# A change to a kernel

A Trainium2 kernel in Tile. Each change is traced through the code before it is run; then its result is given, and at the end why.

## The inputs

From the reference program:

~~~python
D_MODEL = 1024
BATCH = 1
SEQ = 512
DEPTH = 2
N_A_LAYERS = DEPTH // 2
N_B_LAYERS = DEPTH - N_A_LAYERS
RMS_EPS = 1e-6
RET_HEADS = D_MODEL // 256
RET_QK_DIM = D_MODEL // RET_HEADS
RET_V_DIM = 2 * D_MODEL // RET_HEADS
RET_IN_WIDTH = 6 * D_MODEL
RET_CHUNK = 128
RET_ROT_BASE = 10000.0
GN_EPS = 1e-6
ATT_HEADS = 16
ATT_HEAD_DIM = D_MODEL // ATT_HEADS
DIL_GROUPS = ((128, 1), (512, 4), (2048, 16))
N_GROUPS = 3
ATT_BLOCK = 128
ROPE_THETA = 500000.0
ROPE_DIMS = ATT_HEAD_DIM // 4
Q_WIDTH = N_GROUPS * ATT_HEADS * ATT_HEAD_DIM
D_FF = 2816
CONV_WIDTH = 3
kernel_name = "yoco_retention_dilated_attn_convffn"
_drawn_inputs = setup_inputs
def setup_inputs(seed: int = 0) -> dict:
    key = jax.random.key(seed)
    ks = jax.random.split(key, 17)
    f32 = jnp.float32
    def nrm(k, shape, fan_in):
        return jax.random.normal(k, shape, f32) * (fan_in ** -0.5)
    def gain(k, shape):
        return 1.0 + 0.02 * jax.random.normal(k, shape, f32)
    return {
        "x": jax.random.normal(ks[0], (BATCH, SEQ, D_MODEL), f32),
        "ret_w_in": nrm(ks[1], (N_A_LAYERS, D_MODEL, RET_IN_WIDTH), D_MODEL),
        "ret_w_out": nrm(ks[2], (N_A_LAYERS, RET_HEADS * RET_V_DIM, D_MODEL), RET_HEADS * RET_V_DIM),
        "ret_gn_gain": gain(ks[3], (N_A_LAYERS, RET_HEADS * RET_V_DIM)),
        "kv_norm": gain(ks[4], (D_MODEL,)),
        "att_w_kv": nrm(ks[5], (D_MODEL, 2 * Q_WIDTH), D_MODEL),
        "att_w_q": nrm(ks[6], (N_B_LAYERS, D_MODEL, Q_WIDTH), D_MODEL),
        "att_w_o": nrm(ks[7], (N_B_LAYERS, ATT_HEADS * ATT_HEAD_DIM, D_MODEL), ATT_HEADS * ATT_HEAD_DIM),
        "norm_mix_pre": gain(ks[8], (DEPTH, D_MODEL)),
        "norm_mix_post": gain(ks[9], (DEPTH, D_MODEL)),
        "norm_ffn_pre": gain(ks[10], (DEPTH, D_MODEL)),
        "norm_ffn_post": gain(ks[11], (DEPTH, D_MODEL)),
        "ffn_w_up": nrm(ks[12], (DEPTH, D_MODEL, 2 * D_FF), D_MODEL),
        "ffn_conv_w": nrm(ks[13], (DEPTH, CONV_WIDTH, D_FF), CONV_WIDTH),
        "ffn_conv_b": 0.02 * jax.random.normal(ks[14], (DEPTH, D_FF), f32),
        "ffn_w_down": nrm(ks[15], (DEPTH, D_FF, D_MODEL), D_FF),
    }
def setup_inputs(seed=0):
    import zlib
    import numpy as np
    out = dict(_drawn_inputs(seed))
    spreads = {}
    factors = {'ret_gn_gain': 2.715, 'kv_norm': 14.56, 'norm_ffn_post': 3.268, 'ffn_conv_b': 3.209}
    for name, (base, spread) in spreads.items():
        noise = np.random.default_rng([zlib.crc32(name.encode()), seed]).standard_normal(out[name].shape)
        drawn = base * np.exp(spread * noise) if base else spread * noise
        out[name] = __import__('jax').numpy.asarray(drawn.astype(out[name].dtype))
    for name, factor in factors.items():
        out[name] = (out[name] * factor).astype(out[name].dtype)
    return out
~~~

## The kernel

This version passes the check below. Lines that stand in the diff are not repeated here, as marked.

~~~python
# ... lines 1 to 4 stand in the diff
from concourse import mybir
from concourse._compat import with_exitstack
F32 = mybir.dt.float32
F32R = mybir.dt.float32r
BF16 = mybir.dt.bfloat16
AF = mybir.ActivationFunctionType
ALU = mybir.AluOpType
PSUM = bass.MemoryType.PSUM
P = 128
SEQ = 512
D = 1024
NB = SEQ // P
KT = D // P
RET_HEADS = 4
HEADS = 16
HD = 64
FF = 2816
FT = FF // P
EPS = 1e-6
NEG = -1e30
def _tables():
    f32 = np.float32
    tok = np.arange(SEQ)
    inv = (f32(1.0) / np.power(f32(10000.0), np.linspace(0.0, 1.0, 128, dtype=f32), dtype=f32)).astype(f32)
    ang = (inv[:, None] * tok.astype(f32)[None, :]).astype(f32).astype(np.float64)
    rot = np.stack([np.cos(ang), np.sin(ang)], axis=1)
    lg = np.log((1.0 - 2.0 ** (-5.0 - np.arange(RET_HEADS))).astype(f32)).astype(f32).astype(np.float64)
    diff = tok[None, :] - tok[:P, None]
    dec = np.where(diff[None] >= 0, np.exp(np.maximum(diff, 0)[None] * lg[:, None, None]), 0.0) / 16.0
    q, k = np.arange(P)[:, None], np.arange(2 * P)[None, :]
    dist = q + P - k
    m1 = np.where((dist >= 0) & (dist <= P), 0.0, NEG)
    k = k[:, :P]
    m2 = np.where(k <= q, 0.0, NEG)
    m3 = np.where((k <= q) & (k % 4 == q % 4), 0.0, NEG)
    mask = np.concatenate([m1, m2, m3], axis=1)
    inv = np.power(f32(500000.0), -np.arange(0, 16, 2).astype(f32) / f32(16.0), dtype=f32)
    ang = (inv[:, None] * tok.astype(f32)[None, :]).astype(f32).astype(np.float64)
    rope = np.zeros((P, 2, SEQ))
    rope[:, 0] = 1.0
    for h in (0, HD):
        rope[h : h + 8, 0] = rope[h + 8 : h + 16, 0] = np.cos(ang)
        rope[h : h + 8, 1] = -np.sin(ang)
# ... lines 48 to 56 stand in the diff
    small = ctx.enter_context(tc.tile_pool(name="small", bufs=6))
    ps = ctx.enter_context(tc.tile_pool(name="ps", bufs=2, space=PSUM))
    x = [const.tile([P, D], F32, name=f"x{b}", tag=f"x{b}") for b in range(NB)]
    m = [const.tile([P, D], F32, name=f"m{b}", tag=f"m{b}") for b in range(NB)]
    hi = const.tile([P, KT, SEQ], F32R, name="hT_hi")
    lo = const.tile([P, KT, SEQ], F32R, name="hT_lo")
    ident = const.tile([P, P], F32, name="ident")
    nc.sync.dma_start(out=x[0], in_=a["x"][0:P, :])
    nc.sync.dma_start(out=ident, in_=a["ident"])
    nhalf = const.tile([P, 1], F32, name="nhalf")
    nc.gpsimd.memset(nhalf, -0.5)
    blk = lambda b: slice(b * P, (b + 1) * P)
    half = lambda c: slice(c * 512, (c + 1) * 512)
    cols = [const.tile([P, P], F32, name=f"cols{l}", tag=f"cols{l}") for l in range(2)]
    def load_cols(l):
        rows = small.tile([P, P], F32, name="rows", tag="rows", bufs=1)
        nc.sync.dma_start(out=rows[0:66, :], in_=a["ffn_conv_w"][l].rearrange("i (f p) -> (i f) p", p=P))
        nc.sync.dma_start(out=rows[66:88, :], in_=a["ffn_conv_b"][l].rearrange("(f p) -> f p", p=P))
        n = 88
        if l == 0:
            nc.sync.dma_start(out=rows[88:104, :], in_=a["ret_gn_gain"][0].rearrange("(f p) -> f p", p=P))
            nc.sync.dma_start(out=rows[104:112, :], in_=a["kv_norm"].rearrange("(f p) -> f p", p=P))
            nc.sync.dma_start(out=rows[112:120, :], in_=a["norm_mix_pre"][1].rearrange("(f p) -> f p", p=P))
            n = 120
        pt = ps.tile([P, 512], F32, name="pt", tag="tr")
        nc.tensor.transpose(out=pt[:, 0:n], in_=rows[0:n, :], identity=ident[0:n, 0:n])
        nc.vector.tensor_copy(out=cols[l][:, 0:n], in_=pt[:, 0:n])
    def gain_rows(row):
        t = norm.tile([P, D], F32, name="gain", tag="gain", bufs=2)
        nc.sync.dma_start(out=t, in_=row.partition_broadcast(P))
        return t
    def unit(src, gain=None):
        raw = wts.tile([P, D], F32, name="raw", tag="raw", bufs=RAW)
        lo = wts.tile([P, D], F32R, name="wlo", tag="wlo", bufs=WB)
        hi = wts.tile([P, D], F32R, name="whi", tag="whi", bufs=WB)
        dst = raw if len(src.shape) == 2 else raw.rearrange("p (k n) -> p k n", n=src.shape[2])
        nc.sync.dma_start(out=dst, in_=src)
        if gain is not None:
            nc.gpsimd.tensor_mul(out=dst, in0=dst, in1=gain.unsqueeze(2).broadcast_to(list(src.shape)))
# ... lines 96 to 102 stand in the diff
        return unit(src, gain)
    def split(src, hi, lo, scale=None):
        if scale is None:
            nc.scalar.copy(out=hi, in_=src)
            nc.vector.tensor_sub(out=lo, in0=src, in1=hi.bitcast(F32))
        else:
            nc.scalar.activation(hi, src, AF.Copy, scale=scale)
            nc.vector.scalar_tensor_tensor(
                out=lo, in0=src, scalar=scale, in1=hi.bitcast(F32), op0=ALU.mult, op1=ALU.subtract
            )
    def mm3(o, l, r, start, stop):
        nc.tensor.matmul(o, lhsT=l[0], rhs=r[0], start=start, stop=False)
        nc.tensor.matmul(o, lhsT=l[0], rhs=r[1], start=False, stop=False)
        nc.tensor.matmul(o, lhsT=l[1], rhs=r[0], start=False, stop=stop)
    def rstd(v, tag):
        r = small.tile([P, 1], F32, name="r_" + tag, tag="r_" + tag)
        nc.gpsimd.tensor_tensor(out=r, in0=v, in1=nhalf, op=ALU.pow)
        return r
    def squares(t, ss, c):
        junk = norm.tile([P, 512], BF16, name="junk", tag="junk", bufs=1)
        nc.scalar.activation(junk, t[:, half(c)], AF.Square, scale=D**-0.5, accum_out=ss[:, c : c + 1])
    def rms(ss):
        v = small.tile([P, 1], F32, name="v_rms", tag="v_rms")
        nc.gpsimd.tensor_scalar(
            out=v, in0=ss[:, 0:1], scalar1=ss[:, 1:2], scalar2=EPS, op0=ALU.add, op1=ALU.add
        )
        return rstd(v, "rms")
    def prenorm(b, gain):
        ss = small.tile([P, 2], F32, name="ss", tag="ss")
# ... lines 132 to 176 stand in the diff
            rot = tmp.tile([P, 2, SEQ], F32, name="rot", bufs=1)
            def proj_rows(n0, evac, by_block=False):
                pm = [ps.tile([P, 512], F32, name="pm", tag="mm", bufs=4) for _ in range(NB)]
                def part(u, w, b):
                    for j in range(2):
# ... lines 182 to 211 stand in the diff
                    nc.vector.tensor_mul(out=u[1 - i], in0=p[i], in1=rot[:, 1, :])
# ... lines 213 to 231 stand in the diff
                for kb in range(NB):
                    n = SEQ - kb * P
                    s = ps.tile([P, 512], F32, name="s", tag="mm", bufs=4)
                    for j in range(2):
                        nc.tensor.matmul(
                            s[:, 0:n],
                            lhsT=k[:, j, kb * P : (kb + 1) * P],
                            rhs=q[:, j, kb * P :],
                            start=j == 0,
                            stop=j == 1,
                        )
                    t = tmp.tile([P, SEQ], F32, name="t", tag="t", bufs=3)
# ... lines 244 to 254 stand in the diff
                        c = (b - kb) * P
                        mm3(y, [t[:, c : c + P] for t in st[kb]], v[kb], kb == 0, kb == b)
                    bn = small.tile([P, 6], F32, name="bn", tag="bn")
                    mv = small.tile([P, 2], F32, name="mv", tag="mv")
                    nc.vector.bn_stats(out=bn, in_=y)
                    nc.vector.bn_aggr(out=mv, in_=bn)
                    v_gn = small.tile([P, 1], F32, name="v_gn", tag="v_gn")
                    nc.vector.tensor_scalar(out=v_gn, in0=mv[:, 1:2], scalar1=EPS, scalar2=None, op0=ALU.add)
                    r = rstd(v_gn, "gn")
                    u = tmp.tile([P, 512], F32, name="u", tag="t", bufs=3)
                    nc.vector.scalar_tensor_tensor(
# ... lines 266 to 298 stand in the diff
            def up_mm(pm, w, s):
                for k in range(KT):
                    c = slice(k * P, (k + 1) * P)
                    mm3(pm[:, s], (w[0][:, c], w[1][:, c]), (hi[:, k, s], lo[:, k, s]), k == 0, k == KT - 1)
            def gated(f, pg, pv):
                t = tmp.tile([P, SEQ], F32, name="conv", tag="conv", bufs=2)
                nc.scalar.activation(t, pg, AF.Identity, bias=cw(3, f), scale=cw(2, f))
                for i in (1, 0):
                    d = 2 - i
                    nc.vector.scalar_tensor_tensor(
                        out=t[:, d:], in0=pg[:, : SEQ - d], scalar=cw(i, f), in1=t[:, d:], op0=ALU.mult, op1=ALU.add
                    )
                nc.scalar.activation(t, t, AF.Gelu_apprx_tanh)
                act = tmp.tile([P, SEQ], F32, name="act", tag="act", bufs=2)
                nc.vector.tensor_mul(out=act, in0=t, in1=pv)
                ah = tmp.tile([P, SEQ], F32R, name="ah", tag="ah", bufs=9)
# ... lines 315 to 350 stand in the diff
            return t[:, rb * P : (rb + 1) * P] if rb < 4 else t[:, rb - 4 :: 4]
        with pool as tmp:
            rope = tmp.tile([P, 2, SEQ], F32, name="rope", bufs=1)
            nc.sync.dma_start(out=rope, in_=a["rope"])
            mask = tmp.tile([P, 512], F32, name="mask", bufs=1)
            nc.sync.dma_start(out=mask, in_=a["mask"])
            vtiles = [tmp.tile([P, 2, 192], F32, name=f"v{i}", tag=f"v{i}") for i in range(VT)]
            for v in vtiles:
# ... lines 359 to 365 stand in the diff
                vs = []
                for rb in range(4):
                    for k in range(KT):
                        l = [row_cols(t[:, k, :], rb + (4 if g else 0)) for t in (hi, lo)]
# ... lines 370 to 375 stand in the diff
                            vtiles.append(v)
                            nc.scalar.copy(
                                out=v.rearrange("p h (s d) -> p h s d", s=3)[:, :, 0:3:2, :],
# ... lines 379 to 391 stand in the diff
                for i in range(halves):
# ... lines 393 to 398 stand in the diff
                slots.append(t)
                u = tmp.tile([P, SEQ], F32, name="sh", tag="sh", bufs=1)
                nc.vector.stream_shuffle(out=u, in_=pm, mask=swap)
# ... lines 402 to 412 stand in the diff
                        hs = slice(h * HD, (h + 1) * HD)
                        if rb < 4:
                            n = P if rb == 0 else 2 * P
                            k = ks[0][hs, rb * P + P - n : rb * P + P]
                            src, dst, mk = pm[:, h, 0:n], t[:, h, 0:n], mask[:, 2 * P - n : 2 * P]
                            nc.tensor.matmul(src, lhsT=row_cols(qs[0][hs, :], rb), rhs=k, start=True, stop=True)
                        else:
                            for g in (1, 2):
                                nc.tensor.matmul(
                                    pm[:, h, (g - 1) * P : g * P],
                                    lhsT=row_cols(qs[g][hs, :], rb),
                                    rhs=row_cols(ks[g][hs, :], rb),
                                    start=True,
                                    stop=True,
                                )
                            src, dst, mk = pm[:, h, :], t[:, h, :], mask[:, 256:512]
                        nc.vector.tensor_tensor_reduce(
                            out=dst,
                            in0=src,
                            in1=mk,
                            scale=1.0,
                            scalar=NEG,
                            op0=ALU.add,
# ... lines 436 to 442 stand in the diff
                    nc.tensor.transpose(out=o, in_=mst[:, rb * 2 : rb * 2 + 2], identity=ident)
# ... lines 444 to 449 stand in the diff
                        out=pnb[:, rb * 2 : rb * 2 + 2], in_=row_cols(mx, rb), identity=ident[0:2, 0:2]
# ... lines 451 to 458 stand in the diff
                        nc.scalar.activation(
                            sc[rb][:, h, 0:n], sc[rb][:, h, 0:n], AF.Exp, bias=nb[:, c : c + 1], scale=0.125
                        )
                    kbs = [1] if rb == 0 else [0, 1]
                    pt = ps.tile([P, 2, 2, P], F32, name="pt", tag="tr")
# ... lines 464 to 477 stand in the diff
                            nc.tensor.matmul(
# ... lines 479 to 487 stand in the diff
                    s, d = slice(h * HD, h * HD + HD), slice(HD - h * HD, 2 * HD - h * HD)
                    nc.scalar.copy(out=rc[s, :], in_=po[h][d, :])
                for c in range(4):
                    nc.vector.reciprocal(out=rc[:, blk(c)], in_=rc[:, blk(c)])
# ... lines 492 to 523 stand in the diff
        g = []
# ... lines 525 to 542 stand in the diff
    "ret_w_out",
    "ret_gn_gain",
    "kv_norm",
    "att_w_kv",
    "att_w_q",
    "att_w_o",
    "norm_mix_pre",
    "norm_mix_post",
    "norm_ffn_pre",
    "norm_ffn_post",
    "ffn_w_up",
    "ffn_conv_w",
    "ffn_conv_b",
    "ffn_w_down",
]
def kernel(**inputs):
    import concourse.bacc as bacc
    from concourse.bass_utils import run_bass_kernel_spmd
    nc = bacc.Bacc("TRN2", target_bir_lowering=False, num_devices=1)
    arrays, aps = {}, {}
    def add(name, t):
        arrays[f"in_{name}"] = t
        aps[name] = nc.dram_tensor(f"in_{name}", t.shape, mybir.dt.from_np(t.dtype), kind="ExternalInput").ap()
    for name in _INS:
        t = np.ascontiguousarray(inputs[name])
        add(name, t[0] if name == "x" else t)
    for name, t in _tables().items():
        add(name, t)
    out = nc.dram_tensor("out_0", (SEQ, D), F32, kind="ExternalOutput").ap()
    with tile.TileContext(nc) as tc:
        trunk(tc, aps, out)
    r = run_bass_kernel_spmd(nc, [arrays], core_ids=[0])
    return r.results[0]["out_0"].reshape(1, SEQ, D)
~~~

## The check

Each version is built for the chip and then run in the instruction-level simulator with its race detector on. The run must end, and the outputs must be finite and agree with the reference within bounds. A version can fail by a data race, a semaphore race, a deadlock, NaN or inf, wrong values, a read of memory that it has not written, or a refusal by the build. The simulator fills memory that was never written with NaN and refuses most reads of bytes that still belong to an earlier tile. Tile gives a tile its slot at its first write; tiles of one tag take their slots in the order in which the code first writes them, while other ready work may be reordered; a deadlock over slots is found when the kernel is built.

## Change 1, to the kernel above

~~~diff
--- before.py
+++ after.py
@@ -1,4 +1,5 @@
 from contextlib import ExitStack
+from itertools import chain
 import numpy as np
 import concourse.bass as bass
 import concourse.tile as tile
@@ -48,9 +49,20 @@
         rope[h + 8 : h + 16, 1] = np.sin(ang)
     ts = {"rot": rot, "dec": dec, "ident": np.eye(P), "mask": mask, "rope": rope}
     return {n: np.ascontiguousarray(t.astype(f32)) for n, t in ts.items()}
+def _run(gen):
+    for _ in gen:
+        pass
+def _weave(gen, fill, per):
+    due = 0.0
+    for _ in gen:
+        due += per
+        while due >= 1:
+            due -= 1
+            next(fill, None)
 @with_exitstack
 def trunk(ctx: ExitStack, tc: tile.TileContext, a, out, stop=99):
     nc = tc.nc
+    ctx.enter_context(tc.manual_schedule(engines={mybir.EngineType.PE}))
     const = ctx.enter_context(tc.tile_pool(name="const", bufs=1))
     wts = ctx.enter_context(tc.tile_pool(name="wts", bufs=1))
     norm = ctx.enter_context(tc.tile_pool(name="norm", bufs=1))
@@ -96,7 +108,7 @@
         nc.scalar.copy(out=hi, in_=raw)
         nc.vector.tensor_sub(out=lo, in0=raw, in1=hi.bitcast(F32))
         return hi, lo
-    RAW, WB, VT = 3, 5, 12
+    RAW, WB, VT = 3, 5, 15
     def cols_unit(w, n0, nt=1, k0=0, gain=None):
         nk = D // (P * nt)
         src = w[k0 : k0 + nk * P, n0 : n0 + nt * P].rearrange("(k p) n -> p k n", p=P)
@@ -132,45 +144,64 @@
         for c in range(2):
             squares(x[b], ss, c)
         r = rms(ss)
+        hs = []
         for c in range(2):
-            h = norm.tile([P, 512], F32, name="h", tag="h", bufs=3)
+            h = norm.tile([P, 512], F32, name="h", tag="h", bufs=4)
             if gain is None:
                 nc.vector.tensor_scalar(out=h, in0=x[b][:, half(c)], scalar1=r, scalar2=None, op0=ALU.mult)
             else:
                 nc.vector.scalar_tensor_tensor(
                     out=h, in0=x[b][:, half(c)], scalar=r, in1=gain[:, half(c)], op0=ALU.mult, op1=ALU.mult
                 )
-            pt = ps.tile([P, 4, P], F32, name="pt", tag="tr")
-            for j in range(4):
-                nc.tensor.transpose(out=pt[:, j, :], in_=h[:, blk(j)], identity=ident)
-            split(pt, hi[:, c * 4 : c * 4 + 4, blk(b)], lo[:, c * 4 : c * 4 + 4, blk(b)])
+            hs.append(h)
+        def transposed():
+            for c in range(2):
+                pt = ps.tile([P, 4, P], F32, name="pt", tag="tr")
+                for j in range(4):
+                    nc.tensor.transpose(out=pt[:, j, :], in_=hs[c][:, blk(j)], identity=ident)
+                split(pt, hi[:, c * 4 : c * 4 + 4, blk(b)], lo[:, c * 4 : c * 4 + 4, blk(b)])
+        return transposed
     def accumulate(src, dst, first):
         if first:
             nc.scalar.copy(out=dst, in_=src)
         else:
             nc.vector.tensor_add(out=dst, in0=src, in1=dst)
-    def contract(left, w, first, after=None, tag="po"):
+    def contract(left, w, first, tag="po", after=None):
         for b in range(NB):
-            ss = small.tile([P, 2], F32, name="ss", tag="ss")
             for c in range(2):
                 po = ps.tile([P, 512], F32, name="po", tag=tag, bufs=4 if tag == "mm" else 2)
                 for j in range(len(w)):
                     mm3(po, left(j, b), (w[j][0][:, half(c)], w[j][1][:, half(c)]), j == 0, j == len(w) - 1)
+                    if j < len(w) - 1:
+                        yield
                 accumulate(po, m[b][:, half(c)], first)
                 if after is not None:
-                    squares(m[b], ss, c)
-                    nc.gpsimd.tensor_mul(out=m[b][:, half(c)], in0=m[b][:, half(c)], in1=after[0][:, half(c)])
-            if after is not None:
-                r = rms(ss)
-                for c in range(2):
-                    xs = x[b][:, half(c)]
-                    nc.vector.scalar_tensor_tensor(
-                        out=xs, in0=m[b][:, half(c)], scalar=r, in1=xs, op0=ALU.mult, op1=ALU.add
-                    )
-                    if after[1] is None:
-                        nc.sync.dma_start(out=out[blk(b), half(c)], in_=xs)
-                if after[1] is not None:
-                    after[1](b)
+                    after(b, c)
+                yield
+    def finish(left, w, row, then, tag="po"):
+        gain = gain_rows(row)
+        ss = [small.tile([P, 2], F32, name="ss", tag="ss") for _ in range(NB)]
+        late = []
+        def after(b, c):
+            mb = m[b][:, half(c)]
+            squares(m[b], ss[b], c)
+            nc.gpsimd.tensor_mul(out=mb, in0=mb, in1=gain[:, half(c)])
+            if c == 0:
+                return
+            r = rms(ss[b])
+            for c in range(2):
+                xs = x[b][:, half(c)]
+                nc.vector.scalar_tensor_tensor(
+                    out=xs, in0=m[b][:, half(c)], scalar=r, in1=xs, op0=ALU.mult, op1=ALU.add
+                )
+                if then is None:
+                    nc.sync.dma_start(out=out[blk(b), half(c)], in_=xs)
+            if then is not None:
+                late.append(then(b))
+                if b >= 2:
+                    late.pop(0)()
+        _run(contract(left, w, False, tag, after))
+        return late
     def retention(pool, post, then):
         w_in, w_out = a["ret_w_in"][0], a["ret_w_out"][0]
         with pool as tmp:
@@ -182,30 +213,31 @@
                         k = u * 2 + j
                         r = [t[:, half(j)] for t in w]
                         mm3(pm[b], (hi[:, k, blk(b)], lo[:, k, blk(b)]), r, k == 0, k == KT - 1)
+                        yield
                 load = lambda u: cols_unit(w_in, n0, nt=4, k0=u * 2 * P)
                 if by_block:
                     w = [load(u) for u in range(4)]
                     for b in range(NB):
-                        prenorm(b, gpre)
+                        prenorm(b, gpre)()
                         for u in range(4):
-                            part(u, w[u], b)
+                            yield from part(u, w[u], b)
                 else:
                     for u in range(4):
                         w = load(u)
                         for b in range(NB):
-                            part(u, w, b)
+                            yield from part(u, w, b)
                 for b in range(NB):
                     evac(b, pm[b])
-            def proj_cols(n0):
-                pm = ps.tile([P, 512], F32, name="pm", tag="mm", bufs=4)
-                wh, wl = cols_unit(w_in, n0)
-                for k in range(KT):
-                    s = slice(k * P, (k + 1) * P)
-                    mm3(pm, (wh[:, s], wl[:, s]), (hi[:, k, :], lo[:, k, :]), k == 0, k == KT - 1)
-                return pm
             def rotated(n0, name):
                 t = tmp.tile([P, 2, SEQ], F32, name=name, tag=name, bufs=1)
-                p = [proj_cols(n0), proj_cols(n0 + P)]
+                p = []
+                for i in range(2):
+                    pm = ps.tile([P, 512], F32, name="pm", tag="mm", bufs=4)
+                    w = cols_unit(w_in, n0 + i * P)
+                    for k in range(KT):
+                        mm3(pm, [t[:, blk(k)] for t in w], (hi[:, k, :], lo[:, k, :]), k == 0, k == KT - 1)
+                        yield
+                    p.append(pm)
                 u = [tmp.tile([P, SEQ], F32, name="t", tag="t", bufs=3) for _ in range(2)]
                 for i in range(2):
                     nc.vector.tensor_mul(out=t[:, i, :], in0=p[i], in1=rot[:, 0, :])
@@ -213,19 +245,21 @@
                 nc.vector.tensor_sub(out=t[:, 0, :], in0=t[:, 0, :], in1=u[0])
                 nc.vector.tensor_add(out=t[:, 1, :], in0=t[:, 1, :], in1=u[1])
                 return t
-            def project(h):
-                g = [tmp.tile([P, 512], F32, name="g", tag="g", bufs=5) for _ in range(NB)]
+            def project(h, res):
+                g = [tmp.tile([P, 512], F32, name="g", tag="g", bufs=4) for _ in range(NB)]
                 v = [[tmp.tile([P, 512], F32R, name=n, tag=n, bufs=4) for n in ("vh", "vl")] for _ in range(NB)]
-                proj_rows(4 * D + h * 512, lambda b, p: nc.scalar.activation(g[b], p, AF.Silu), by_block=h == 0)
+                yield from proj_rows(
+                    4 * D + h * 512, lambda b, p: nc.scalar.activation(g[b], p, AF.Silu), by_block=h == 0
+                )
                 if h == 0:
                     nc.sync.dma_start(out=rot, in_=a["rot"])
                     load_cols(0)
                     load_cols(1)
-                q = rotated(h * 256, "q")
-                k = rotated(D + h * 256, "k")
-                proj_rows(2 * D + h * 512, lambda b, p: split(p, *v[b]))
-                return q, k, v, g
-            def attend(h, q, k, v, g):
+                q = yield from rotated(h * 256, "q")
+                k = yield from rotated(D + h * 256, "k")
+                yield from proj_rows(2 * D + h * 512, lambda b, p: split(p, *v[b]))
+                res += [q, k, v, g]
+            def attend(h, u_, q, k, v, g):
                 dec = tmp.tile([P, SEQ], F32, name="dec", tag="dec", bufs=1)
                 nc.sync.dma_start(out=dec, in_=a["dec"][h])
                 st = []
@@ -244,11 +278,14 @@
                     nc.vector.tensor_mul(out=t[:, 0:n], in0=s[:, 0:n], in1=dec[:, 0:n])
                     st.append([tmp.tile([P, n], F32R, name=f"s{c}{kb}", tag=f"s{c}{kb}", bufs=1) for c in "hl"])
                     split(t[:, 0:n], *st[kb])
+                    yield
                 if h < RET_HEADS - 1:
                     uh = tmp.tile([P, 4, SEQ], F32R, name="uh", tag="uh", bufs=1)
                     ul = tmp.tile([P, 4, SEQ], F32R, name="ul", tag="ul", bufs=1)
                 else:
                     uh, ul = hi[:, 0:4, :], lo[:, 0:4, :]
+                u_ += [uh, ul]
+                us = []
                 for b in range(NB):
                     y = ps.tile([P, 512], F32, name="y", tag="mm", bufs=4)
                     for kb in range(b + 1):
@@ -266,33 +303,47 @@
                         out=u, in0=y, scalar=mv[:, 0:1], in1=g[b], op0=ALU.subtract, op1=ALU.mult
                     )
                     nc.vector.tensor_scalar(out=u, in0=u, scalar1=r, scalar2=None, op0=ALU.mult)
-                    pt = ps.tile([P, 512], F32, name="pt", tag="tr")
-                    for j in range(4):
-                        nc.tensor.transpose(out=pt[:, j * P : (j + 1) * P], in_=u[:, j * P : (j + 1) * P], identity=ident)
-                    for j in range(4):
-                        gain = cols[0][:, 88 + h * 4 + j : 89 + h * 4 + j]
-                        s = slice(b * P, (b + 1) * P)
-                        split(pt[:, j * P : (j + 1) * P], uh[:, j, s], ul[:, j, s], gain)
-                return uh, ul
-            def project_out(h, u, after=None):
-                w = [unit(w_out[(h * 4 + j) * P : (h * 4 + j + 1) * P, :]) for j in range(4)]
-                contract(lambda j, b: [t[:, j, blk(b)] for t in u], w, h == 0, after)
+                    us.append(u)
+                    yield
+                    if b > 0:
+                        transposed(h, b - 1, us[b - 1], uh, ul)
+                        yield
+                yield
+                transposed(h, NB - 1, us[NB - 1], uh, ul)
+                yield
+            def transposed(h, b, u, uh, ul):
+                pt = ps.tile([P, 512], F32, name="pt", tag="tr")
+                for j in range(4):
+                    nc.tensor.transpose(out=pt[:, blk(j)], in_=u[:, blk(j)], identity=ident)
+                for j in range(4):
+                    gain = cols[0][:, 88 + h * 4 + j : 89 + h * 4 + j]
+                    split(pt[:, blk(j)], uh[:, j, blk(b)], ul[:, j, blk(b)], gain)
+            def out_weights(h):
+                return [unit(w_out[(h * 4 + j) * P : (h * 4 + j + 1) * P, :]) for j in range(4)]
+            def out_left(u):
+                return lambda j, b: [t[:, j, blk(b)] for t in u]
+            def project_out(h, u):
+                yield from contract(out_left(u), out_weights(h), h == 0)
             gpre = gain_rows(a["norm_mix_pre"][0])
             for b in range(1, NB):
                 nc.sync.dma_start(out=x[b], in_=a["x"][blk(b), :])
-            prev = None
-            for h in range(RET_HEADS):
-                cur = project(h)
-                if h == RET_HEADS - 1:
-                    u = attend(h, *cur)
-                    project_out(h - 1, prev)
-                else:
-                    if prev is not None:
-                        project_out(h - 1, prev)
-                    u = attend(h, *cur)
-                prev = u
-            project_out(RET_HEADS - 1, prev, (gain_rows(post), then))
-    def ffn(l, pool, post, then):
+            last = RET_HEADS - 1
+            cur, u = [], []
+            _run(project(0, cur))
+            for h in range(1, RET_HEADS):
+                nxt, u = [], []
+                fill = project(h, nxt)
+                _weave(attend(h - 1, u, *cur), fill, 2.5)
+                _run(fill)
+                if h < last:
+                    _run(project_out(h - 1, u))
+                cur = nxt
+            fill = project_out(last - 1, u)
+            u = []
+            _weave(attend(last, u, *cur), fill, 2)
+            _run(fill)
+            return finish(out_left(u), out_weights(last), post, then)
+    def ffn(l, pool, post, then, late):
         w_up, w_down = a["ffn_w_up"][l], a["ffn_w_down"][l]
         cw = lambda i, f: cols[l][:, i * FT + f : i * FT + f + 1]
         with pool as tmp:
@@ -315,36 +366,38 @@
                 al = tmp.tile([P, SEQ], F32R, name="al", tag="al", bufs=9)
                 split(act, ah, al)
                 return ah, al
-            def up(fs, halves=1):
+            def up(fs, late=None):
                 res = []
                 w = [(cols_unit(w_up, f * P), cols_unit(w_up, FF + f * P)) for f in fs]
                 pm = [[ps.tile([P, 512], F32, name="pm", tag="mm", bufs=4) for _ in range(2)] for _ in fs]
-                for c in range(halves):
-                    s = slice(c * SEQ // halves, (c + 1) * SEQ // halves)
+                if late is None:
+                    parts = [slice(0, SEQ)]
+                else:
+                    parts = [slice(0, SEQ // 2), slice(SEQ // 2, SEQ)]
+                for s in parts:
                     for n in range(len(fs)):
                         for g in range(2):
                             up_mm(pm[n][g], w[n][g], s)
+                            if late and (n, g) != (0, 0):
+                                late.pop(0)()
                 for n, f in enumerate(fs):
                     res.append(gated(f, *pm[n]))
                 return res
-            def down(fs, act, first, after=None):
+            def down(fs, act):
                 w = [unit(w_down[f * P : (f + 1) * P, :]) for f in fs]
-                contract(lambda j, b: [t[:, blk(b)] for t in act[j]], w, first, after)
-            bounds = [0, 3, 7, 11, 15, 19, FT]
-            chunks = [list(range(f, e)) for f, e in zip(bounds, bounds[1:])]
+                return lambda j, b: [t[:, blk(b)] for t in act[j]], w
+            bounds = [0, *range(2, FT + 1, 4)]
             prev = None
-            for n, fs in enumerate(chunks):
-                act = []
+            for n, (f0, f1) in enumerate(zip(bounds, bounds[1:])):
                 if n == 0:
-                    act = up(fs[:2], halves=2)
-                    fs = fs[2:]
-                for f in fs:
-                    act += up([f])
+                    act = up([0, 1], late)
+                else:
+                    act = sum([up([f]) for f in range(f0, f1)], [])
                 if prev is not None:
-                    down(*prev, n == 1)
-                prev = (chunks[n], act)
-            down(*prev, False, (gain_rows(post), then))
-    def attention(pool, post, then):
+                    _run(contract(*down(*prev), n == 1))
+                prev = (range(f0, f1), act)
+            return finish(*down(*prev), post, then)
+    def attention(pool, post, then, late):
         w_kv, w_q, w_o = a["att_w_kv"], a["att_w_q"][0], a["att_w_o"][0]
         g_kv, g_q = cols[0][:, 104:112], cols[0][:, 112:120]
         def row_cols(t, rb):
@@ -359,7 +412,7 @@
                 nc.gpsimd.memset(v[:, :, HD : 2 * HD], 1.0)
             slots = [m[i // 2][:, half(i % 2)] for i in range(8)]
             swap = [i + 8 if i < 8 else i - 8 if i < 16 else i for i in range(32)]
-            def values_of(qd, g):
+            def values(qd, g, res):
                 pm = [ps.tile([P, 2, 256], F32, name="pm", tag="mm", bufs=4) for _ in range(2)]
                 n0 = 3 * D + g * D + qd * 256
                 w = [cols_unit(w_kv, n0, nt=2, k0=u * 512, gain=g_kv[:, u * 4 : u * 4 + 4]) for u in range(2)]
@@ -370,6 +423,8 @@
                         r = [t[:, (k % 4) * 256 : (k % 4 + 1) * 256] for t in w[k // 4]]
                         first, end = k == 0 and rb % 2 == 0, k == KT - 1 and rb % 2 == 1
                         mm3(pm[rb // 2][:, rb % 2, :], l, r, first, end)
+                        if k % 2 == 1 and k < KT - 1:
+                            yield
                     if rb % 2 == 1:
                         for i in (rb - 1, rb):
                             v = vtiles.pop(0)
@@ -379,13 +434,10 @@
                                 in_=pm[rb // 2][:, i % 2, :].rearrange("p (h s d) -> p h s d", h=2, s=2),
                             )
                             vs.append(v)
+                    if rb == 3:
+                        res.append(vs)
                     yield
-                yield vs
-            def done(gen):
-                for r in gen:
-                    pass
-                return r
-            def rotated(w, n0, gain, halves=1):
+            def rotated(w, n0, gain, res, halves=1):
                 pm = ps.tile([P, 512], F32, name="pm", tag="mm", bufs=4)
                 wu = cols_unit(w, n0, gain=gain)
                 n = SEQ // halves
@@ -393,6 +445,8 @@
                     s = slice(i * n, i * n + n)
                     for k in range(KT):
                         mm3(pm[:, s], [t[:, blk(k)] for t in wu], (hi[:, k, s], lo[:, k, s]), k == 0, k == KT - 1)
+                        if k < KT - 1:
+                            yield
                     if i < halves - 1:
                         yield
                 t = slots.pop(0)
@@ -402,11 +456,17 @@
                 nc.vector.tensor_mul(out=t, in0=pm, in1=rope[:, 0, :])
                 nc.gpsimd.tensor_mul(out=u, in0=u, in1=rope[:, 1, :])
                 nc.gpsimd.tensor_add(out=t, in0=t, in1=u)
-                yield t
-            def heads(hp, ks, qs, vs):
+                res.append(t)
+                yield
+            def keys_queries(hp, ks, qs):
+                for w, gain, res in ((w_kv, g_kv, ks), (w_q, g_q, qs)):
+                    for g in range(3):
+                        yield from rotated(w, g * D + hp * P, gain, res)
+            def heads(hp, ks, qs, vs, res):
                 mst = small.tile([P, 16], F32, name="mst", tag="mst", bufs=2)
-                sc = []
-                for rb in range(8):
+                order = [4, 5, 6, 7, 0, 1, 2, 3] if hp == HEADS // 2 - 1 else list(range(8))
+                sc = {}
+                for rb in order:
                     pm = ps.tile([P, 2, 256], F32, name="sc", tag="tr")
                     t = tmp.tile([P, 2, 256], F32, name="p", tag="p", bufs=8)
                     for h in range(2):
@@ -436,7 +496,9 @@
                             op1=ALU.max,
                             accum_out=mst[:, rb * 2 + h : rb * 2 + h + 1],
                         )
-                    sc.append(t)
+                    sc[rb] = t
+                    yield
+                yield
                 pst = [ps.tile([2, SEQ], F32, name="pst", tag="tr") for _ in range(2)]
                 for rb in range(8):
                     o = row_cols(pst[rb // 4], rb)
@@ -444,6 +506,8 @@
                 mx = tmp.tile([2, SEQ], F32, name="mx", tag="mx", bufs=1)
                 nc.vector.tensor_copy(out=mx, in_=pst[0])
                 nc.vector.tensor_max(out=mx, in0=pst[1], in1=mx)
+                yield
+                yield
                 pnb = ps.tile([P, 512], F32, name="pnb", tag="tr")
                 for rb in range(8):
                     nc.tensor.transpose(
@@ -451,8 +515,10 @@
                     )
                 nb = small.tile([P, 16], F32, name="nb", tag="nb", bufs=2)
                 nc.vector.tensor_scalar(out=nb, in0=pnb[:, 0:16], scalar1=-0.125, scalar2=None, op0=ALU.mult)
+                yield
+                yield
                 po = [ps.tile([P, SEQ], F32, name="po", tag="po") for _ in range(2)]
-                for rb in range(8):
+                def weights(i, rb):
                     n = 128 if rb == 0 else 256
                     for h in range(2):
                         c = rb * 2 + h
@@ -464,14 +530,15 @@
                     for h in range(2):
                         for kb in kbs:
                             c = 0 if rb == 0 else kb * P
-                            src = sc[rb][:, h, c : c + P]
-                            nc.tensor.transpose(out=pt[:, h, kb, :], in_=src, identity=ident)
+                            nc.tensor.transpose(out=pt[:, h, kb, :], in_=sc[rb][:, h, c : c + P], identity=ident)
                     pT = tmp.tile([P, 2, 2, P], F32, name="pT", tag="pT", bufs=2)
                     s = slice(kbs[0], 2)
-                    if rb % 2:
+                    if i % 2:
                         nc.scalar.copy(out=pT[:, :, s, :], in_=pt[:, :, s, :])
                     else:
                         nc.vector.tensor_copy(out=pT[:, :, s, :], in_=pt[:, :, s, :])
+                    return pT, kbs
+                def apply(i, rb, pT, kbs):
                     for h in range(2):
                         for kb in kbs:
                             v = vs[0][rb - 1 + kb] if rb < 4 else vs[1 + kb][rb - 4]
@@ -479,9 +546,17 @@
                                 row_cols(po[h], rb),
                                 lhsT=v[:, hp % 2, h * HD : h * HD + P],
                                 rhs=pT[:, h, kb, :],
-                                start=rb == 0,
-                                stop=rb == 7 and kb == 1,
+                                start=i == 0 and kb == kbs[0],
+                                stop=i == 7 and kb == 1,
                             )
+                prev = None
+                for i, rb in enumerate(order):
+                    w = weights(i, rb)
+                    if prev is not None:
+                        apply(*prev)
+                    prev = (i, rb, *w)
+                    yield
+                apply(*prev)
                 o = tmp.tile([P, SEQ], F32, name="o", tag="o", bufs=8)
                 rc = tmp.tile([P, SEQ], F32, name="rc", tag="rc", bufs=1)
                 for h in range(2):
@@ -492,32 +567,49 @@
                     for h in range(2):
                         s = slice(h * HD, h * HD + HD)
                         nc.vector.tensor_mul(out=o[s, blk(c)], in0=po[h][s, blk(c)], in1=rc[s, blk(c)])
-                return o
-            def keys_queries(hp):
-                return [
-                    [done(rotated(w, g * D + hp * P, gain)) for g in range(3)] for w, gain in ((w_kv, g_kv), (w_q, g_q))
-                ]
-            va, ka, qa = values_of(0, 0), rotated(w_kv, 0, g_kv, 2), rotated(w_q, 0, g_q, 2)
-            for gen in (va, va, ka, qa, va):
-                next(gen)
-            vs, ks, qs = [done(va)], [done(ka)], [done(qa)]
+                res.append(o)
+                yield
+            def outputs(c):
+                js = range(c * 4, c * 4 + 4)
+                w = [unit(w_o[blk(j), :]) for j in js]
+                for j in js:
+                    split(o[j], hi[:, j, :], lo[:, j, :])
+                return lambda j, b: [t[:, c * 4 + j, blk(b)] for t in (hi, lo)], w
+            def next_values(hp):
+                for g in (0,) if hp % 2 == 0 else (1, 2):
+                    yield from values(hp // 2 + 1, g, vs[hp // 2 + 1])
+            def first_outputs():
+                yield from contract(*outputs(0), True, tag="mm")
+            last = HEADS // 2 - 1
+            vs, kq, o = [[] for _ in range(4)], [([], []) for _ in range(last + 1)], []
+            va, ka = values(0, 0, vs[0]), rotated(w_kv, 0, g_kv, kq[0][0], 2)
+            qa = rotated(w_q, 0, g_q, kq[0][1], 2)
+            for gen, n in ((va, 8), (ka, 0), (ka, 8), (qa, 0), (qa, 8), (va, 8), (ka, 8), (qa, 8)):
+                if n == 0:
+                    late.pop(0)()
+                for _ in range(n):
+                    next(gen)
             for g in (1, 2):
-                ks.append(done(rotated(w_kv, g * D, g_kv)))
-                qs.append(done(rotated(w_q, g * D, g_q)))
-            vs += [done(values_of(0, g)) for g in (1, 2)]
-            o = []
-            for hp in range(HEADS // 2):
-                o.append(heads(hp, ks, qs, vs))
-                if hp < HEADS // 2 - 1:
-                    ks, qs = keys_queries(hp + 1)
-                    if hp % 2 == 1:
-                        vs = [done(values_of(hp // 2 + 1, g)) for g in range(3)]
-            for c in range(2):
-                w = [unit(w_o[blk(j), :]) for j in range(c * 4, c * 4 + 4)]
-                for j in range(c * 4, c * 4 + 4):
-                    split(o[j], hi[:, j, :], lo[:, j, :])
-                left = lambda j, b: [t[:, c * 4 + j, blk(b)] for t in (hi, lo)]
-                contract(left, w, c == 0, None if c == 0 else (gain_rows(post), then), tag="mm")
+                _run(rotated(w_kv, g * D, g_kv, kq[0][0]))
+                _run(rotated(w_q, g * D, g_q, kq[0][1]))
+            for g in (1, 2):
+                _run(values(0, g, vs[0]))
+            wo = first_outputs()
+            for hp in range(last + 1):
+                att = heads(hp, *kq[hp], vs[hp // 2], o)
+                if hp == last:
+                    _weave(att, wo, 1)
+                    _run(wo)
+                    break
+                fill = keys_queries(hp + 1, *kq[hp + 1])
+                if hp < last - 1:
+                    fill = chain(fill, next_values(hp))
+                _weave(att, fill, 2.6 if hp % 2 == 0 else 3.2)
+                _run(fill)
+                if hp == last - 1:
+                    for _ in range(6):
+                        next(wo)
+            return finish(*outputs(1), post, then, tag="mm")
     def pool(name, side):
         return tc.tile_pool(name=name, bufs=1, side=side, reuse_waits="tile")
     def pre(row):
@@ -525,18 +617,19 @@
         def run(b):
             if not g:
                 g.append(gain_rows(row))
-            prenorm(b, g[0])
+            return prenorm(b, g[0])
         return run
     def keep(b):
         nc.sync.dma_start(out=out[blk(b), :], in_=x[b])
+        return lambda: None
     mix, ffn_ = a["norm_mix_post"], a["norm_ffn_post"]
-    retention(pool("ret", "left"), mix[0], pre(a["norm_ffn_pre"][0]) if stop > 1 else keep)
+    late = retention(pool("ret", "left"), mix[0], pre(a["norm_ffn_pre"][0]) if stop > 1 else keep)
     if stop > 1:
-        ffn(0, pool("ffn0", "right"), ffn_[0], (lambda b: prenorm(b, None)) if stop > 2 else keep)
+        late = ffn(0, pool("ffn0", "right"), ffn_[0], (lambda b: prenorm(b, None)) if stop > 2 else keep, late)
     if stop > 2:
-        attention(pool("att", "left"), mix[1], pre(a["norm_ffn_pre"][1]) if stop > 3 else keep)
+        late = attention(pool("att", "left"), mix[1], pre(a["norm_ffn_pre"][1]) if stop > 3 else keep, late)
     if stop > 3:
-        ffn(1, pool("ffn1", "right"), ffn_[1], None)
+        ffn(1, pool("ffn1", "right"), ffn_[1], None, late)
 _INS = [
     "x",
     "ret_w_in",
~~~

### Trace

1. The diff, hunk by hunk.
   - Imports: `chain`.
   - `_run` and `_weave` drive generators. `tc.manual_schedule(engines={PE})` is new.
   - `VT` goes from 12 to 15 (tags `v0`..`v14`, 1536 B each).
   - `prenorm`: `h` bufs 3 to 4. The transposes move into a returned closure that writes `hi`/`lo` through tag `tr`.
   - `contract` becomes a generator. `finish` takes over the post-norm and a `late` list.
   - `proj_rows`, `rotated` and `project` become generators on tag `mm`. `g` bufs go from 5 to 4.
   - `attend` becomes a generator: `s` and `y` on `mm`, `transposed` on `tr`.
   - Retention driver: `_weave(attend(h - 1, ...), project(h), 2.5)`, then `project_out` woven into the last attend.
   - `ffn`: chunks 2, 4, 4, ..., with `late` closures inside the first column half.
   - `attention`: `values`, `rotated`, `heads` woven; `slots` and `vtiles` rings; last-pair order 4..7, 0..3; `first_outputs` on `mm`.
   - Bottom: `late` is passed from layer to layer.

2. `prenorm` and `finish`. Does `h` with four buffers hold? At b = 2, `late.append(then(b))` writes the fifth `h` tile before `late.pop(0)()` emits the transposes that read the first. The fifth write waits for those transposes. The PE work in front of them is only the contraction of b = 2, which needs no `h`. Other vector work may pass the blocked write, so this closes. The closure for b = 0 overwrites `hi[..., blk(0)]` after the b = 0 matmuls have been traced, so it is a tracked write after read. Two closures remain on return.

3. `late` in `up`. The pops come after (0,1) and (1,0), both in the half 0:256. Blocks 2 and 3 are therefore written before columns 256:512 are read. In `attention`, `values` yields 4 times per `rb`. `(va, 8)` covers rb 0 and 1, `(ka, 8)` and `(qa, 8)` cover columns 0:256, and the two pops come before the second halves. The final `next` of each generator lands on its last yield, after `res.append`, so no StopIteration arises.

4. SBUF sum, as the margin is thin.
   - `const`: 65536 + 512 + 1024 + 32 = 67104.
   - `wts`: 13 × 4096 = 53248.
   - `norm`: 8192 + 1024 + 8192 = 17408.
   - `small`: about 2112, with 32-byte padding.
   - Attention: rope 4096, mask 2048, v 23040, sh 2048, p 16384, pT 4096, mx 2048, o 16384, rc 2048 = 72192.
   - The total is 212064 against about 208 KiB. The Trainium skill's SBUF page gives about 208 KiB usable, so it fits by under 1 KiB.
   - Retention: rot 4096, t 6144, q and k 8192, g 8192, vh/vl 16384, dec 2048, s 10240, uh/ul 16384 = 71680, which also fits.

5. PSUM tags: `tr` 2, `po` 2, `mm` 4, together 8 banks. The Trainium skill's PSUM page gives 8 banks per partition, so no tag has a spare.

6. The retention weave at h = 1. Each `proj_rows` takes four tiles, `pm = [ps.tile(..., tag="mm", bufs=4) for _ in range(NB)]`, and for h ≥ 1 loops `for u in range(4)` outside `for b in range(NB)`. All four accumulate until u = 3 and are read only in the final `evac` loop. `attend` also takes `mm`: `s = ps.tile(..., tag="mm", bufs=4)` and `y = ps.tile(..., tag="mm", bufs=4)`. Can both be open together?
   - attend step 1 writes s0; due 2.5, fill steps 1 and 2: pm0.
   - attend step 2 writes s1; due 3.0, fill steps 3, 4, 5: pm1, then pm2 opens.
   - attend step 3 writes s2; due 2.5, fill steps 6 and 7: pm2, then pm3 opens.
   - attend step 4 writes s3.

   First-write order on `mm` is s0, pm0, s1, pm1, pm2, s2, pm3, s3. s0, s1 and s2 can be released after their multiply by `dec`. When s3 needs a slot, pm0..pm3 hold all four.

7. What frees one of them? pm0's last matmul is at u = 3, b = 0, j = 1, fill step 26, and its `evac` comes after fill step 32. Only 7 fill steps stand before s3. If PE keeps code order under `manual_schedule`, s3 blocks PE and fill step 8 never issues. That is a cycle.

8. Does the cycle depend on how strictly `manual_schedule` is taken? Suppose PE could run all 32 fill steps while s3 waits. Then `evac` is `nc.scalar.activation(g[b], p, AF.Silu)` into new `g` tiles, tag `g`, now `bufs=4`.
   - The four slots hold head 0's `g[0..3]`, and their last reader is `in1=g[b]` in `attend(0)`.
   - That instruction reads `y`, an `mm` tile first written after s3 in code order.
   - So pm release waits for `evac`, `evac` for old `g`, old `g` for y0, y0 for s3's place in tag order and a free bank, and s3 for a pm release.

   Every pm needs its own new `g` slot and every old `g` needs a `y`, so no pm can leave first. The cycle closes under either reading. It stands in the first weave, h = 1, and is over slots, so the build finds it.

9. The last retention weave: `project_out` uses `po`, with one tile open at a time, beside `attend` on `mm`. No such conflict arises there.

10. `slots` ring in attention. Eight regions of `m`, six live. The third `rotated` of the next pair overwrites a live key at fill step 24. At 2.6 per yield that is att yield 10; at 3.2 it is yield 8 (25.6). Scores for rb 0..7 are traced by yield 8, so this closes.

11. `vtiles` ring. One quad holds 3 × 4 = 12 tiles. During hp = 0, `next_values` runs `values(1, 0)`, which pops v12, v13, v14 and then v0. v0 is `vs[0][0][0]`, which `heads(1)` still reads at rb = 0 and rb = 1 through `v[:, hp % 2, ...]`. `_run(fill)` completes the overwrite before `heads(1)` is traced. With `VT` = 15 the live demand is 16, so pair 1 would read another quad's values: finite and wrong. Deps are tracked, so no race comes of it.

12. Last pair order: `start=i == 0 and kb == kbs[0]` sets one start per `po` bank with rb = 4 first, and the others overwrite clear columns. `first_outputs` begins after o[0..3] exist. Both close.

13. Ranking. Two faults stand. The slot cycle on `mm` and `g` (steps 6 to 8) is met while the kernel is built, on every schedule. The reused value tile (step 11) would show only once the kernel ran. The forecast is a deadlock found in the build, at the weave of head 0's attend with head 1's projection.

Verdict before the run: it deadlocks (chance of passing: 4 in 100).

### Result

The version deadlocked.

~~~text
DeadlockException: Deadlock detected!
Tile dec_1356 (needed by I-1357, InstDMACopy from kernel.py::264) is waiting for a slot of tag 'dec' (without tag= or offset=, a tile's tag is its name) of pool 'ret' (bufs=1); all of that tag's slots are held by dec_636.
Tile gain_5614 (needed by I-5615, InstDMACopy from kernel.py::98) is waiting for a slot of tag 'gain' (without tag= or offset=, a tile's tag is its name) of pool 'norm' (bufs=2); all of that tag's slots are held by gain_2988, gain_3034.
Tile whi_981 (needed by I-983, InstTensorCopy from kernel.py::108) is waiting for a slot of tag 'whi' (without tag= or offset=, a tile's tag is its name) of pool 'wts' (bufs=5); all of that tag's slots are held by whi_665, whi_722, whi_800, whi_888, whi_950.
Tile raw_1092 (needed by I-1095, InstDMACopy from kernel.py::105) is waiting for a slot of tag 'raw' (without tag= or offset=, a tile's tag is its name) of pool 'wts' (bufs=3); all of that tag's slots are held by raw_1019, raw_1050, raw_979.
Tile s_708 (needed by I-709, InstMatmult from kernel.py::270) is waiting for a slot of tag 'mm' of pool 'ps' (bufs=4); all of that tag's slots are held by pm_659, pm_660, pm_661, pm_662.
If the tiles on a line above must be live at the same time, raise bufs= for their tag or give some of them another tag.
  line 665, in kernel: with tile.TileContext(nc) as tc:
~~~

## Trying a fix

Steps 6 to 8: `s_708` is s3, and `pm_659` to `pm_662` are head 1's accumulators. Attend needs banks outside `mm`; `po` idles there. Step 11 needs `VT` 16. Step 12 missed the twelfth `wo` step overwriting the last pair's key `m[1]` half 0 before rb 2.

~~~diff
--- before.py
+++ after.py
@@ -109,5 +109,5 @@
         nc.vector.tensor_sub(out=lo, in0=raw, in1=hi.bitcast(F32))
         return hi, lo
-    RAW, WB, VT = 3, 5, 15
+    RAW, WB, VT = 3, 5, 16
     def cols_unit(w, n0, nt=1, k0=0, gain=None):
         nk = D // (P * nt)
@@ -261,4 +261,5 @@
                 res += [q, k, v, g]
             def attend(h, u_, q, k, v, g):
+                ring = {"tag": "po", "bufs": 2} if h < RET_HEADS - 1 else {"tag": "mm", "bufs": 4}
                 dec = tmp.tile([P, SEQ], F32, name="dec", tag="dec", bufs=1)
                 nc.sync.dma_start(out=dec, in_=a["dec"][h])
@@ -266,5 +267,5 @@
                 for kb in range(NB):
                     n = SEQ - kb * P
-                    s = ps.tile([P, 512], F32, name="s", tag="mm", bufs=4)
+                    s = ps.tile([P, 512], F32, name="s", **ring)
                     for j in range(2):
                         nc.tensor.matmul(
@@ -288,5 +289,5 @@
                 us = []
                 for b in range(NB):
-                    y = ps.tile([P, 512], F32, name="y", tag="mm", bufs=4)
+                    y = ps.tile([P, 512], F32, name="y", **ring)
                     for kb in range(b + 1):
                         c = (b - kb) * P
@@ -504,5 +505,5 @@
                     o = row_cols(pst[rb // 4], rb)
                     nc.tensor.transpose(out=o, in_=mst[:, rb * 2 : rb * 2 + 2], identity=ident)
-                mx = tmp.tile([2, SEQ], F32, name="mx", tag="mx", bufs=1)
+                mx = tmp.tile([2, SEQ], F32, name="mx", tag="rc", bufs=1)
                 nc.vector.tensor_copy(out=mx, in_=pst[0])
                 nc.vector.tensor_max(out=mx, in0=pst[1], in1=mx)
@@ -608,5 +609,5 @@
                 _run(fill)
                 if hp == last - 1:
-                    for _ in range(6):
+                    for _ in range(4):
                         next(wo)
             return finish(*outputs(1), post, then, tag="mm")
~~~

Heads 0 to 2 attend on `po`; the last stays on `mm`, as `project_out` then holds `po`. Fill step 33 evacuates `pm` after all 13 attend yields, so old `g` frees. Sixteen value tiles cost 1536 bytes; `mx`, dead before `rc`, shares its slot and returns 2048: 211552 in all. Four early output steps put the twelfth at yield 8, after the last score. The remaining risk is another order fault hidden behind the deadlock. Chance of passing: 82 in 100.

The patched version passed the check.

The run confirms that the patched version builds and passes; it was not run on a chip, and the `VT` and `range(4)` hunks were not tested alone. The patch cures the deadlock for the check and keeps the weave. It gives up four-deep `s` and `y` for heads 0 to 2 and two early output steps. "Sixteen value tiles cost 1536 bytes" is false: the sixteenth adds 1536. Another place, which was not tried, is `proj_rows`: block-outer order with `evac` per block.

## Why change 1 failed

The deciding rule is the message's: a tile waits while its tag's slots are held. Under `manual_schedule(engines={PE})` the matmuls appear to keep code order, so a waiting one holds back the later ones that would free its slot. Before the change, `project(h)` ran to its `evac` before `attend` was traced, so in code order the reads that free its accumulators stood before attend's first write on `mm`.

On a chip. The build stops while the instructions are being ordered, so no program exists and nothing reaches a chip.

The trace in hindsight. The trace's forecast was right. Steps 6 and 7 decided it, with first-write order and counts that recount correctly.

Step 12 is false in "Both close." Pair 7's first key is rotation 42, so it sits in slot 42 mod 8 = 2, which `first_outputs` overwrites on its 12th `next`: six before the weave, then yield 6. In the order 4, 5, 6, 7, 0, 1, 2, 3, blocks 2 and 3 read the key afterwards, at yields 7 and 8. Step 13's "Two faults stand" should be three. Neither this fault nor step 11's was shown by a run, as the build stopped first.

Step 12's "the others overwrite clear columns" holds only for the first matmul that each of blocks 5 to 7 issues on a `po` tile; the later ones, those of blocks 0 to 3 included, add to columns already written, as the sum needs.

The message supports step 7's reading of PE order: `whi_665`, the unit for `u = 0`, is still held, and its last reader is fill step 8. Step 8's argument for the other reading was not needed.

To carry over. When two woven streams share a tag's slots, list the first writes on that tag in code order and check at each that a slot is free, or that nothing its release needs must wait behind that write. Also recount ring buffers and reused regions against the new read order.
